# A change to a kernel

A Trainium2 kernel in raw Bass. Each change is traced through the code before it is run; then its result is given, and at the end why.

## The inputs

From the reference program:

~~~python
D_MODEL = 1024
BATCH = 1
SEQ = 256
DEPTH = 1
D_MIX = D_MODEL
D_MLSTM = D_MIX // 2
D_DIFF = D_MIX - D_MLSTM
ML_HEADS = 4
ML_HD = D_MLSTM // ML_HEADS
CONV_W = 4
CHUNK = 128
DA_HEADS = 4
DA_VD = D_DIFF // DA_HEADS
DA_QD = DA_VD // 2
Q_BLOCK = 128
REL_BUCKETS = 32
REL_MAX_DIST = 128
N_GROUPS = 4
EXP_PER_GROUP = 8
N_EXPERTS = N_GROUPS * EXP_PER_GROUP
TOP_K_FINE = 2
D_FF_EXP = 512
EPS = 1e-6
SUBLN_EPS = 1e-5
IN_COLS = 3 * D_MLSTM + 3 * D_DIFF
DEPTH_2 = 2
SSD_D_INNER = D_MODEL
SSD_HEADDIM = 64
SSD_HEADS = SSD_D_INNER // SSD_HEADDIM
SSD_GROUPS = 2
SSD_HPG = SSD_HEADS // SSD_GROUPS
SSD_STATE = 128
SSD_CONV = 4
SSD_CHUNK = 128
SSD_CONV_DIM = SSD_D_INNER + 2 * SSD_GROUPS * SSD_STATE
RET_HEADS = 4
RET_QK_DIM = 128
RET_HEAD_V = D_MODEL // RET_HEADS
RET_CHUNK = 128
ROPE_BASE = 10000.0
ATT_Q_HEADS = 16
ATT_KV_HEADS = 2
ATT_GROUP = ATT_Q_HEADS // ATT_KV_HEADS
ATT_HEAD_DIM = D_MODEL // ATT_Q_HEADS
WINDOW = 128
ATT_BLOCK = 128
N_BRANCH = 3
D_FF = 2816
def setup_inputs(seed=0):
    out = dict(first_inputs(seed))
    for name, value in second_inputs(seed + 1).items():
        if name != "x":
            out[name + "_2"] = value
    return out
def setup_inputs(seed=0):
    import zlib
    import numpy as np
    out = dict(_drawn_inputs(seed))
    spreads = {}
    factors = {'b_rg': 2.87, 'attn_sinks_2': 6.082}
    for name, (base, spread) in spreads.items():
        noise = np.random.default_rng([zlib.crc32(name.encode()), seed]).standard_normal(out[name].shape)
        drawn = base * np.exp(spread * noise) if base else spread * noise
        out[name] = __import__('jax').numpy.asarray(drawn.astype(out[name].dtype))
    for name, factor in factors.items():
        out[name] = (out[name] * factor).astype(out[name].dtype)
    return out
~~~

## The kernel

This version passes the check below. Parts that the changes do not touch are left out, as marked.

~~~python
from contextlib import ExitStack, contextmanager
import math
import concourse.bass as bass
import numpy as np
from concourse import mybir
P = 128
T = 256
TT = T // P
D = 1024
KT = D // P
UNIT = 2048
SLOTS = 6
# ... lines 13 to 15 left out
EXPERTS = 32
GROUPS = 4
PER_GROUP = 8
FE = 512
CAP = 32
PASSES = T // CAP
QUAD = 4
QUADS = EXPERTS // QUAD
# ... lines 24 to 59 left out
    out, at = {}, 0
# ... lines 61 to 70 left out
        assert name not in where, name
# ... lines 72 to 140 left out
MID_SPLIT = (("z.0", "xdt", "xbc.3"), ("z.1", "ro", "rkT.1"), ("z.2", "columns", "dt"), ("z.3", "xdt", "z.0"),
# ... lines 142 to 190 left out
        (b, use), (of, held_use) = self.where[job], self.where[held]
# ... lines 192 to 194 left out
class Units:
    def __init__(self, landed_sems, parts_sem, units, slots, base, parts_base, B, l=None):
        self.landed_sems, self.parts_sem, self.base, self.B, self.l = landed_sems, parts_sem, base, B, l
        self.parts_base, self.slots = parts_base, slots
        self.names = [n for n, _ in units]
        self.ends = dict(units)
        self.index = {n: i for i, n in enumerate(self.names)}
# ... lines 202 to 204 left out
    def slot(self, name):
        return self.slots[self.index[name]]
# ... lines 207 to 209 left out
        return max(j for j, of in enumerate(self.slots) if of == s)
    def landed(self, name):
# ... lines 212 to 216 left out
    def given_back(self, name):
        if self.ends[name] is not None:
            return self.B.filled(self.ends[name])
        n = self.parts_base + self.part[name] + 1
        return self.parts_sem, (n if self.l is None else self.l * len(self.part) + n)
# ... lines 222 to 227 left out
class Flags:
    def __init__(self, make, prefix, per, l=None, before={}):
        self.make, self.prefix, self.per, self.l, self.before = make, prefix, per, l, before
        self.sems, self.raised, self.asked = {}, {}, {}
    def sem(self, name):
        if name not in self.sems:
            self.sems[name] = self.make(f"{self.prefix}{name}")
        return self.sems[name]
    def __getitem__(self, name):
        self.raised[name] = self.raised.get(name, 0) + 1
        return self.sem(name)
    def at(self, name, k=1):
        self.asked[name] = max(k, self.asked.get(name, 0))
        n = k + self.before.get(name, 0)
        assert n > 0, name
        return self.sem(name), (n if self.l is None else self.l * self.per.get(name, 1) + n)
# ... lines 244 to 248 left out
class Progress:
# ... lines 250 to 256 left out
    def sem(self, name):
        if name not in self.loads:
            self.loads[name] = self.make(name)
        return self.loads[name]
    def __getitem__(self, name):
        engine = self.where[name][0]
        self.raised[engine].append(name)
        return self.sems[engine]
    def at(self, name, k=1):
        engine, counts = self.where[name]
        return self.sems[engine], counts[k - 1]
    def settle(self):
        for engine, names in self.flat.items():
            assert self.raised[engine] == names, (engine, self.raised[engine])
class Chain:
    def __init__(self, engine, sem, base=0, per=0, l=None):
        self.engine, self.sem, self.base, self.per, self.l, self.n = engine, sem, base, per, l, 0
    def __call__(self, ins):
        self.n += 1
        n = self.base + self.n
        ins.then_inc(self.sem, 1)
        self.engine.wait_ge(self.sem, n if self.l is None else self.l * self.per + n)
# ... lines 279 to 282 left out
def split(ap, n):
    return ap.rearrange("p (n b) -> p n b", n=n)
class Memory:
    def __init__(self, area):
        self.area, self.at, self.high = area, 0, 0
    def take(self, n):
        ap = self.area[:, self.at:self.at + n]
        self.at += n
        self.high = max(self.high, self.at)
        return ap
def square_sums(act, x, scratch, sums, flag):
    for t in range(TT):
        act.activation(scratch[:, t, :], x[:, t, :], ACT.Square, scale=D ** -0.5, accum_out=sums[:, t:t + 1]).then_inc(flag(), 1)
# ... lines 296 to 329 left out
def project_columns(pe, B, U, ps, ring, job, unit, moving, ready=None):
    B.claim(pe, job)
    pe.wait_ge(*U.landed(unit))
    w = ring[U.slot(unit)].rearrange("p (k n) -> p k n", k=KT)
# ... lines 334 to 340 left out
def project_rows(pe, B, U, ps, ring, jobs, units, held):
    for u, unit in enumerate(units):
        pe.wait_ge(*U.landed(unit))
        w = ring[U.slot(unit)].rearrange("p (k n) -> p k n", k=KT // 2)
        for t in range(TT):
            if u == 0:
                B.claim(pe, jobs[t])
            for k in range(KT // 2):
                kk = u * (KT // 2) + k
                mm = pe.matmul(ps[B.bank(jobs[t])][:], held[:, kk, t * P:(t + 1) * P], w[:, k, :],
                               start=kk == 0, stop=kk == KT - 1)
            if u == 1:
# ... lines 353 to 358 stand in the diff
            wait_too(i)
        before = U.before(i)
        if before is not None:
            sp.wait_ge(*U.given_back(U.names[before]))
        elif U.l is not None:
# ... lines 364 to 371 stand in the diff
    act.wait_ge(F.sem("const_in"), 16)
    def first_unit(name):
        home = HIGH_HOME[name]
        earlier = [n for n in FIRST_SPLIT[:FIRST_SPLIT.index(name)] if HIGH_HOME[n] == home]
        if earlier:
            act.wait_ge(*U.given_back(earlier[-1]))
        act.wait_ge(*U.landed(name))
        act.activation(m.high[home], m.ring[U.slot(name)], ACT.Copy).then_inc(F["unit_hi"], 1)
    def evict(job, dst):
        act.wait_ge(*B.filled(job))
# ... lines 382 to 450 left out
    act.wait_ge(*F.at("ym", 1))
# ... lines 452 to 454 left out
    act.wait_ge(*F.at("ym", 2))
# ... lines 456 to 465 left out
    act.activation(m.junk, m.x[:, 0, :], ACT.Square, scale=D ** -0.5, accum_out=m.ss[:, 0:1]).then_inc(F["n2.ss"], 1)
# ... lines 467 to 469 left out
    act.wait_ge(*F.at("n2.ss"))
    act.activation(m.junk, m.x[:, 1, :], ACT.Square, scale=D ** -0.5, accum_out=m.ss[:, 1:2]).then_inc(F["n2.ss"], 1)
    act.wait_ge(*F.at("lg_max"))
    for t in range(TT):
        act.activation(m.r.eg[:, t, :], m.r.lg[:, t, 0:4], ACT.Exp, bias=m.r.nmg[:, t:t + 1],
                       accum_out=m.r.sg[:, t:t + 1]).then_inc(F["lg_exp"], 1)
    act.wait_ge(*F.at("le_diff"))
    act.activation(m.r.e2, m.r.e2, ACT.Exp).then_inc(F["le_exp"], 1)
# ... lines 478 to 484 left out
def first_pool(pool, step, m, B, F):
    step(pool.memset(m.half, -0.5))
    pool.wait_ge(F.sem("const_in"), 16)
    for t in range(TT):
        pool.wait_ge(*F.at("n1.ss", t + 1))
# ... lines 490 to 494 left out
    for t in range(TT):
        pool.wait_ge(*F.at("n2.ss", t + 1))
        root_of_mean_of(pool, step, m, m.ss, t, F["n2.rstd"])
def first_vector(dve, step, m, ps, B, U, F, M):
    p = m.p
    dve.memset(m.cpad[:, :, 0:3], 0.0).then_inc(F["pad"], 1)
    dve.wait_ge(F.sem("x_in"), 16)
    for t in range(TT):
        dve.wait_ge(*F.at("n1.rstd", t + 1))
        dve.tensor_scalar(m.xn[:, t, :], m.x[:, t, :], m.ss[:, t:t + 1], None, ALU.mult).then_inc(F["n1.xn"], 1)
    def first_unit(name):
        slot = U.slot(name)
        dve.wait_ge(*F.at("unit_hi", FIRST_SPLIT.index(name) + 1))
        dve.tensor_tensor(m.ring_r[slot], m.ring[slot], m.high[HIGH_HOME[name]].bitcast(F32),
                          ALU.subtract).then_inc(F["unit_lo"], 1)
    dve.wait_ge(F.sem("const_in"), 16)
# ... lines 511 to 516 left out
    dve.wait_ge(F.sem("params"), 16)
# ... lines 518 to 522 left out
    dve.tensor_tensor(wroute, wroute, bc(p["g2"], [P, KT, 36]), ALU.mult).then_inc(F["wroute"], 1)
# ... lines 524 to 536 left out
    dve.wait_ge(*B.filled("gates"))
# ... lines 538 to 540 left out
    dve.tensor_scalar(frow[0:4, :], gate[32:36, 0:T], p["bf"][32:36, :], None, ALU.add).then_inc(B.free("gates"), 1)
    dve.wait_ge(*B.drained("gates"))
# ... lines 543 to 639 left out
    def gated(i):
        c = slice(2 * i, 2 * i + 2)
        dve.wait_ge(*B.drained(f"z.{i}"))
        dve.scalar_tensor_tensor(out=m.yT[:, c, :], in0=m.ez[:, c, :], scalar=1.0, in1=m.yT[:, c, :], op0=ALU.add,
                                 op1=ALU.mult).then_inc(F["ym"], 1)
# ... lines 645 to 678 left out
    def normal_rows(t):
        for n in range(2):
            dve.wait_ge(*B.drained(f"out.{n}.{t}"))
        dve.wait_ge(*F.at("n2.rstd", t + 1))
        dve.tensor_scalar(m.xn[:, t, :], m.x[:, t, :], m.ss[:, t:t + 1], None, ALU.mult).then_inc(F["n2.xn"], 1)
    normal_rows(0)
    dve.wait_ge(*F.at("n2.rstd", 2))
# ... lines 686 to 712 left out
def first_tensor(pe, m, ps, B, U, F):
    ident = m.c["ident"]
    ring = m.ring
    pe.wait_ge(F.sem("const_in"), 16)
    turn_rows(pe, B, [f"n1.{i}" for i in range(4)], ps, m.xn, ident, F, "n1")
    def first_unit(name, k):
        pe.wait_ge(*F.at("unit_lo", FIRST_SPLIT.index(name) + 1))
# ... lines 720 to 747 left out
    pe.wait_ge(F.sem("params"), 16)
# ... lines 749 to 768 left out
    mm.then_inc(B.full("gates"), 1)
# ... lines 770 to 891 left out
    def route(t):
        for k in range(KT):
            if k % 2 == 0:
                i = k // 2
                pe.wait_ge(*(F.at(("xcols", "xcols_act")[i % 2], i // 2 + 1) if t == 0 else B.drained(f"n2.{i}")))
# ... lines 897 to 915 left out
def spread_rows(pe, B, ps, job, rows, ident, n, first):
    B.claim(pe, job)
    for k in range(2):
        mm = pe.matmul(ps[B.bank(job)][:, k * T:(k + 1) * T], ident[0:n, first + k:first + k + 1].to_broadcast([n, P]),
                       rows[0:n, :], start=True, stop=True)
    mm.then_inc(B.full(job), 1)
def keep_clock(pe, m, bank, n):
    for _ in range(n):
        pe.matmul(bank[:, 0:T], m.c["ones"][:, 0:P], m.c["ones"], start=True, stop=True)
def route_tensor(pe, m, ps, B, F):
    keep_clock(pe, m, ps[B.bank("n2.2")], 11)
    pe.wait_ge(*F.at("chosen"))
    B.claim(pe, "rank")
    bank, chosen, before, ones = ps[B.bank("rank")], m.r.chosen, m.c["before"], m.c["ones"][:, 0:P]
    pe.matmul(bank[:, 0:32], before, chosen[:, 0, :], start=True, stop=True)
    pe.matmul(bank[:, 32:64], ones, chosen[:, 0, :], start=True, stop=False)
    pe.matmul(bank[:, 32:64], before, chosen[:, 1, :], start=False, stop=True)
    pe.matmul(bank[:, 64:96], ones, chosen[:, 0, :], start=True, stop=False)
    pe.matmul(bank[:, 64:96], ones, chosen[:, 1, :], start=False, stop=True).then_inc(B.full("rank"), 1)
    keep_clock(pe, m, ps[B.bank("n2.2")], 3)
def first_of(dve, step, values, best, prior, out, top):
    n = values.shape[2]
    step(dve.tensor_tensor(out, values, bc(best, [P, TT, n]), ALU.is_equal))
# ... lines 939 to 941 left out
def route_vector(dve, step, m, ps, B, F, M, meanwhile):
    r = m.r
    dve.wait_ge(*B.filled("route"))
    for t in range(TT):
        ins = dve.scalar_tensor_tensor(out=r.lg[:, t, :], in0=ps[B.bank("route")][:, t * 36:(t + 1) * 36],
                                       scalar=m.ss[:, t:t + 1], in1=m.p["broute"], op0=ALU.mult, op1=ALU.add)
    ins.then_inc(B.free("route"), 1)
    dve.wait_ge(*B.drained("route"))
    step(dve.tensor_reduce(r.best1, r.lg[:, :, 0:4], AX.X, ALU.max))
    dve.tensor_scalar(r.nmg, r.best1, -1.0, None, ALU.mult).then_inc(F["lg_max"], 1)
    first_of(dve, step, r.lg[:, :, 0:4], r.best1, m.c["prior4"], r.group, r.best)
    full = [P, TT, GROUPS, PER_GROUP]
    def by_group(rows):
        return rows.rearrange("p t (g j) -> p t g j", g=GROUPS)
    step(dve.tensor_tensor(r.by_group, by_group(r.lg[:, :, 4:36]), bc(r.group, full), ALU.mult))
    step(dve.tensor_reduce(r.le, r.by_group.rearrange("p t g j -> p t j g"), AX.X, ALU.add))
    step(dve.tensor_reduce(r.best1, r.le, AX.X, ALU.max))
    first_of(dve, step, r.le, r.best1, m.c["prior8"], r.hot1, r.best)
    step(dve.scalar_tensor_tensor(out=r.le, in0=r.hot1, scalar=NEG, in1=r.le, op0=ALU.mult, op1=ALU.add))
    step(dve.tensor_reduce(r.best2, r.le, AX.X, ALU.max))
    first_of(dve, step, r.le, r.best2, m.c["prior8"], r.hot2, r.best)
    step(dve.tensor_tensor(r.le, r.hot1, r.hot2, ALU.add))
    dve.tensor_tensor(by_group(r.chosen), bc(r.group, full), r.le.unsqueeze(2).to_broadcast(full),
                      ALU.mult).then_inc(F["chosen"], 1)
    meanwhile()
    dve.tensor_tensor(r.e2, r.best2, r.best1, ALU.subtract).then_inc(F["le_diff"], 1)
    step(dve.memset(r.ranks[:, :, PASSES * EXPERTS:], -1.0))
    dve.wait_ge(*F.at("chosen"))
    dve.wait_ge(*B.filled("rank"))
    bank = ps[B.bank("rank")]
    step(dve.scalar_tensor_tensor(out=r.rank, in0=bank[:, 0:64].rearrange("p (t e) -> p t e", t=TT), scalar=1.0,
                                  in1=r.chosen, op0=ALU.add, op1=ALU.mult))
    dve.tensor_reduce(r.most, bank[:, 64:96], AX.X, ALU.max).then_inc(B.free("rank"), 1)
    step(dve.tensor_scalar(r.ranks[:, :, 0:EXPERTS], r.rank, m.c["first"][:, 0:1], None, ALU.subtract))
    moe_select(dve, m, m.sel, 0).then_inc(M["sel"], 1)
    for t in range(TT):
        ins = dve.tensor_tensor(r.ranks[:, t, EXPERTS:PASSES * EXPERTS].rearrange("p (q e) -> p q e", q=PASSES - 1),
                                r.rank[:, t, :].unsqueeze(1).to_broadcast([P, PASSES - 1, EXPERTS]),
                                bc(m.c["first"][:, 1:], [P, PASSES - 1, EXPERTS]), ALU.subtract)
    step(ins)
    dve.wait_ge(*B.drained("rank"))
    step(dve.tensor_tensor(r.over, bc(r.most, [P, PASSES]), m.c["first"], ALU.is_ge))
    step(dve.tensor_reduce(r.passes, r.over, AX.X, ALU.add))
    dve.tensor_scalar(r.turns_i, r.passes, float(QUADS), None, ALU.mult).then_inc(F["passes"], 1)
    dve.wait_ge(*F.at("lg_exp", 2))
    dve.wait_ge(*F.at("le_exp"))
    step(dve.tensor_scalar(r.w1, r.e2, 1.0, None, ALU.add))
    step(dve.tensor_tensor(r.sg, r.sg, r.w1, ALU.mult))
    step(dve.reciprocal(r.w1, r.sg))
    step(dve.tensor_tensor(r.w2, r.e2, r.w1, ALU.mult))
    step(dve.tensor_tensor(r.hot1, r.hot1, bc(r.w1, [P, TT, PER_GROUP]), ALU.mult))
    step(dve.tensor_tensor(r.hot2, r.hot2, bc(r.w2, [P, TT, PER_GROUP]), ALU.mult))
    step(dve.tensor_tensor(r.hot1, r.hot1, r.hot2, ALU.add))
    step(dve.tensor_tensor(by_group(r.gates[:, :, 0:EXPERTS]), bc(r.group, full), r.hot1.unsqueeze(2).to_broadcast(full),
                           ALU.mult))
    raise_ahead(dve, M, "vector")
    for g in range(2):
        dve.wait_ge(M["gathered"], g + 1)
        gather_columns(dve, m, ps, g).then_inc(M["columns"], 1)
    for t in range(TT):
        ins = dve.tensor_copy(r.gates[:, t, EXPERTS:].rearrange("p (q e) -> p q e", q=PASSES - 1),
# ... lines 1003 to 1030 stand in the diff
    at = turn * QUAD
    cols = m.r.ranks[:, :, bass.ds(at, QUAD)]
    o = out.rearrange("p t (e s) -> p t e s", e=QUAD)
    for t in range(TT):
        ins = dve.tensor_tensor(o[:, t], m.c["slot"].rearrange("p (e s) -> p e s", e=QUAD),
                                bc(cols[:, t, :], [P, QUAD, CAP]), ALU.is_equal)
    return ins
AHEAD = {"vector": ("hidden",) + 3 * ("added",), "scalar": ("rows",), "tensor": ("turned", "hid_turned", "summed")}
def since(n):
    return n + 1
# ... lines 1041 to 1045 left out
def moe_vector(dve, m, ps, M):
    r = m.r
    turns = dve.value_load(r.turns_i[0:1, 0:1], min_val=QUADS, max_val=QUADS * PASSES)
    with dve.Fori(0, turns) as i:
# ... lines 1050 to 1054 left out
        for t in range(TT):
            o = m.selg[:, t].rearrange("p (e s) -> p e s", e=QUAD)
            ins = dve.tensor_tensor(o, o, bc(r.gates[:, t, bass.ds(i * QUAD, QUAD)], [P, QUAD, CAP]), ALU.mult)
        ins.then_inc(M["selg"], 1)
        dve.wait_ge(M["gate_silu"], i + 1)
        dve.wait_ge(M["used"], (i + 1) * LOADS + DOWN_UNIT)
        dve.wait_ge(M["hid_turned"], since(i))
        dve.tensor_tensor(m.hid, m.eg, ps[UP][:], ALU.mult).then_inc(M["hidden"], 1)
# ... lines 1063 to 1070 left out
    return turns
# ... lines 1072 to 1074 left out
def moe_scalar(act, m, ps, M):
    raise_ahead(act, M, "scalar")
    turns = act.value_load(m.r.turns_i[0:1, 0:1], min_val=QUADS, max_val=QUADS * PASSES)
    with act.Fori(0, turns) as i:
        act.wait_ge(M["used"], (i + 1) * LOADS + UP_UNIT)
        act.wait_ge(M["hidden"], since(i))
        act.activation(m.eg, ps[GATE][:], ACT.Silu).then_inc(M["gate_silu"], 1)
# ... lines 1082 to 1086 left out
        for n in range(2):
            act.wait_ge(M["used"], (i + 1) * LOADS + DOWN_UNIT + 4 * (n + 1))
            act.activation(m.ym[:, n * 512:(n + 1) * 512], ps[DOWN + n][:], ACT.Copy).then_inc(M["rows"], 1)
    return turns
# ... lines 1091 to 1098 left out
def moe_tensor(pe, m, ps, F, M, landed):
# ... lines 1100 to 1102 left out
    pe.wait_ge(*F.at("n2.xn", 2))
    moe_gather(pe, m, ps, M)
    pe.wait_ge(*F.at("passes"))
    turns = pe.value_load(m.r.turns_i[0:1, 0:1], min_val=QUADS, max_val=QUADS * PASSES)
    def unit(i, u):
        pe.wait_ge(landed[landing(u)], lands(i, u))
        return split(m.expert_slots[slot_of(u)], QUAD)
    def rows_of(e):
        return slice(e * CAP, (e + 1) * CAP)
    with pe.Fori(0, turns) as i:
        pe.wait_ge(M["hidden"], since(i))
        for first, bank in ((0, GATE), (UP_UNIT, UP)):
            for k in range(KT):
                if bank == GATE and k % 4 == 0:
                    pe.wait_ge(M["columns"], i * 2 + k // 4 + 1)
                w = unit(i, first + k)
                for e in range(QUAD):
                    mm = pe.matmul(ps[bank][rows_of(e), :], m.hc[:, k, rows_of(e)], w[:, e, :], start=k == 0,
                                   stop=k == KT - 1)
                mm.then_inc(M["used"], 1)
# ... lines 1123 to 1136 left out
        def sums(n):
            pe.wait_ge(M["rows"], since(i * 2 + n + 1))
            for t in range(TT):
                if n == 1:
                    pe.wait_ge(M["added"], added_since(i * 4 + t + 1))
                pe.matmul(ps[(SUM, TURN)[t]][:], m.selgT[:, t * P:(t + 1) * P], m.ym[:, n * 512:(n + 1) * 512],
                          start=True, stop=True).then_inc(M["summed"], 1)
        for n in range(2):
            for f in range(4):
                w = unit(i, DOWN_UNIT + n * 4 + f)
                for e in range(QUAD):
                    mm = pe.matmul(ps[DOWN + n][rows_of(e), :], m.hidT[:, f * P + e * CAP:f * P + (e + 1) * CAP],
                                   w[:, e, :], start=f == 0, stop=f == 3)
                mm.then_inc(M["used"], 1)
                if (n, f) == (1, 0):
                    sums(0)
        sums(1)
# ... lines 1154 to 1162 stand in the diff
            load(units[0], quad)
# ... lines 1164 to 1201 stand in the diff
    with sp.Fori(1, turns) as i:
        quad = i % QUADS
        for units in EXPERT_LOADS:
            load_when_read(i, units, bass.ds(quad, 1))
    return turns
BEFORE = {"f1": "f2", "mx": "f1", "f2": "mx"}
def passes_of(stationary, moving):
    return ((stationary[0], moving[0]), (stationary[0], moving[1]), (stationary[1], moving[0]))
def sofar(f, n):
    return n if f == "f2" else 0
def unit_hi(act, m, U, F, names, j, his):
    if j >= len(his):
        act.wait_ge(*U.given_back(names[j - len(his)]))
    act.wait_ge(*U.landed(names[j]))
    act.activation(his[j % len(his)], m.ring[U.slot(names[j])], ACT.Copy).then_inc(F["unit_hi"], 1)
def unit_lo(dve, m, U, F, f, names, j, his):
    slot = U.slot(names[j])
    dve.wait_ge(*F.at("unit_hi", SPLIT_BEFORE[f] + j + 1))
    dve.tensor_tensor(m.ring_r[slot], m.ring[slot], his[j % len(his)].bitcast(F32), ALU.subtract).then_inc(
        F["unit_lo"], 1)
def unit_parts(pe, m, U, F, f, names, j, his, k):
    pe.wait_ge(*F.at("unit_lo", SPLIT_BEFORE[f] + j + 1))
    return [v.rearrange("p (k n) -> p k n", k=k) for v in (his[j % len(his)], m.ring_r[U.slot(names[j])])]
# ... lines 1225 to 1249 left out
def whole_half(pe, B, U, ps, m, job, unit, t, ready=None, between=None):
    pe.wait_ge(*U.landed(unit))
    w = m.ring[U.slot(unit)].rearrange("p (k n) -> p k n", k=KT)
# ... lines 1253 to 1263 left out
def ffn_unit_names(f):
    return [n for n, _ in ffn_units(f)]
# ... lines 1266 to 1285 left out
def ffn_tensor(pe, m, ps, B, U, F, f):
    units = ffn_unit_names(f)
# ... lines 1288 to 1301 left out
    def out_matmuls(parts, kk, n, t):
        job = f"{f}.out.{n}.{t}"
        turns = passes_of([x[:, kk, t * P:(t + 1) * P] for x in (m.hid_r, m.hidlo_r)],
# ... lines 1305 to 1330 left out
def ffn_scalar(act, step, m, ps, B, U, F, f, gain, next_unit, next_columns):
    units = ffn_split_names(f)
# ... lines 1333 to 1354 left out
    if next_unit:
        for j in range(NEXT_UNITS[f]):
            act.wait_ge(*U.given_back(units[len(units) - NEXT_HOME[f] + j]))
# ... lines 1358 to 1381 left out
def bridge_scalar(act, m, ps, B, F, f, next_columns):
    for n, t in OUT_ORDER:
# ... lines 1384 to 1387 left out
        if n == 1:
# ... lines 1389 to 1391 left out
            act.activation(m.xn[:, t, :], m.x[:, t, :], ACT.Square, scale=D ** -0.5,
                           accum_out=m.ss[:, t:t + 1]).then_inc(F[f"{f}.ss"], 1)
def ffn_vector(dve, step, m, ps, B, U, F, f, gain, post, next_unit, next_columns, post_landed=None):
    units = ffn_split_names(f)
# ... lines 1396 to 1438 left out
def bridge_vector(dve, m, ps, B, F, f, post, weight, next_columns):
    def scaled(t):
        dve.wait_ge(*F.at(f"{f}.rstd", t + 1))
        dve.tensor_scalar(m.xn[:, t, :], m.x[:, t, :], m.ss[:, t:t + 1], None, ALU.mult).then_inc(F[f"{f}.xn"], 1)
# ... lines 1443 to 1462 left out
def bridge_pool(pool, step, m, F, f):
    for t in range(TT):
# ... lines 1465 to 1469 left out
        pool.wait_ge(*F.at(f"{f}.ss", t + 1))
# ... lines 1471 to 1483 left out
def mix_tensor(pe, m, ps, B, U, F):
    ident, ring = m.c["ident"], m.ring
# ... lines 1486 to 1499 left out
    def split_rows(jobs, f, units, j, his, held, ready=None):
# ... lines 1501 to 1731 left out
def mid_unit_scalar(act, m, B, U, F, j):
    name, _, read = MID_SPLIT[j]
    act.wait_ge(*B.filled(read))
    act.wait_ge(*U.landed(name))
    act.activation(m.mid_r[j], m.ring[U.slot(name)], ACT.Copy).then_inc(F["unit_hi"], 1)
# ... lines 1737 to 1744 left out
def mix_scalar(act, step, m, ps, B, U, F, next_unit, next_columns):
    lp = m.lp
    def unit(j):
# ... lines 1748 to 1822 left out
    act.activation(m.omean, m.ov, ACT.Copy, scale=-1.0 / T).then_inc(F["o_mean"], 1)
    step(act.activation(m.oshift, m.ov, ACT.Copy, scale=-T ** -1.5))
# ... lines 1825 to 1915 left out
    def end_unit(j):
# ... lines 1917 to 1919 left out
        act.wait_ge(*U.landed(END_SPLIT[j]))
        act.activation(m.ehi_r[j], m.ring[U.slot(END_SPLIT[j])], ACT.Copy).then_inc(F["unit_hi"], 1)
# ... lines 1922 to 1951 left out
    at = 2 * ((i + 2) % 4)
# ... lines 1953 to 1978 left out
def mix_vector(dve, step, m, ps, B, U, F, next_unit, next_columns):
    lp = m.lp
    def unit(j):
# ... lines 1982 to 2033 left out
    for at in (32, 64, 96):
# ... lines 2035 to 2187 left out
    dve.tensor_scalar(m.srs, ps[B.bank("ssum")][:, 0:T], 1.0 / D, EPS, ALU.mult, ALU.add).then_inc(B.free("ssum"), 1)
# ... lines 2189 to 2226 left out
    bridge_vector(dve, m, ps, B, F, "mx", m.post[:, 0:D], 1.0, next_columns)
    for j in range(NEXT_UNITS["mx"]):
        next_unit(j)
LAYER_PER = {f"{f}.{n}": k for f in ("f1", "mx", "f2")
             for n, k in (("ss", 2), ("rstd", 2), ("xn", 2), ("pss", 4), ("prstd", 2), ("x", 2))}
# ... lines 2232 to 2238 left out
LAYER_BEFORE = {f"f2.{n}": 2 for n in ("pss", "prstd", "x", "ss", "rstd", "xn")}
DVE_STEPS, ACT_STEPS, POOL_STEPS = 121, 3, 19
def lay_out(sb, both):
    m = type("Views", (), {})()
    m.x = sb("x", [P, TT, D], F32)[:]
    m.half = sb("minus_half", [P, 8], F32)[:]
    m.ss = sb("sums", [P, TT], F32)[:]
    m.pr = sb("post_roots", [P, TT], F32)[:]
    m.halves = split(sb("half_sums", [P, 2 * TT], F32)[:], 2)
    at, n = offsets(CONST)
    m.const = sb("const", [P, n], F32)
# ... lines 2250 to 2261 stand in the diff
                                sb_f32r("work_parts", 2 * FT * T + 2 * KT * T + HI_BUFFERS * UNIT))
    m.mh_r = rows_r.rearrange("p (t k n) -> p t k n", t=TT, k=KT)
    m.hT, m.hrows, m.hT_r = split(hT, KT), split(hT, TT), split(hT_r, KT)
    m.ring, m.ring_r = ([v[:, s * UNIT:(s + 1) * UNIT] for s in range(SLOTS)] for v in (ring, ring_r))
    S = Memory(area)
# ... lines 2267 to 2277 stand in the diff
    m.p = {k: m.first_area[:, o:o + w] for k, (o, w) in first.items()}
    m.gcols = m.p["g2"]
# ... lines 2280 to 2296 stand in the diff
    assert at >= first["wmq"][0] and low_at + 2 * UNIT <= W.at
    m.high = {"L": area_r[:, low_at:low_at + UNIT], "M": area_r[:, low_at + UNIT:low_at + 2 * UNIT],
              "P": area_r[:, at:at + n], "R": rows_r}
    m.xlo_first_r = split(rows_r, KT)
    m.yhi_first_r = m.hT_r
# ... lines 2302 to 2315 stand in the diff
    rows_low = [rest.take(T) for _ in range(3)]
    assert rest.at <= UNIT
    halves = [[split(slot[:, i * 1024:(i + 1) * 1024], 4) for i in range(2)] for slot in area_slots]
    (mq, mk), (qd, kd) = halves[1], halves[2]
    m.dp = [v.rearrange("p (c h k) -> p c h k", c=2, h=H1) for v in (area_slots[4][:, 0:1024], area_slots[3])]
    v, vd = halves[5]
    m.cols = {"mq": mq, "mk": mk, "qd": qd, "kd": kd, "v": v, "vd": vd}
    m.cv, m.ez = [split(W.take(4 * T), 4) for _ in range(2)]
    m.frow = rows_low + [W.take(T) for _ in range(3)]
    me = W.take(H1 * 3 * P)
    m.me = split(me, H1)
    m.gcol, m.em = W.take(16), W.take(8)
    m.daT = split(W.take(3 * 4 * P), 3)
    m.xT = split(area[:, W.at:W.at + KT * T], KT)
    hm, hsq, yd = [W.take(8 * P) for _ in range(3)]
    dsq = me[:, 0:8 * P]
    m.hm, m.hsq, m.ydh, m.dsqh = [split(v, 8) for v in (hm, hsq, yd, dsq)]
    m.yd, m.dsq = split(yd, TT), split(dsq, TT)
    yT = W.take(KT * T)
# ... lines 2335 to 2341 stand in the diff
    m.hid_r, m.hidlo_r, m.both_r = split(R.take(FT * T), FT), split(R.take(FT * T), FT), split(R.take(KT * 2 * T), KT)
    m.whi_r = [shared_r[0], shared_r[1], hT_r, shared_r[2]]
    W.at = R.at
    m.fe = [W.take(T) for _ in range(2)]
    m.hfull = split(W.take(KT * T), KT)
    assert W.at <= total - kept
    W = Memory(area)
    R = Memory(area_r)
    R.at = HI_BUFFERS * UNIT
    m.mhi_r = [shared_r[2], shared_r[0], shared_r[1]]
    m.mhlo_r = R.take(KT * T).rearrange("p (t k n) -> p t k n", t=TT, k=KT)
    m.sumlo_r = split(area_r[:, 2 * UNIT:3 * UNIT], KT)
    m.ylo_r = [split(area_r[:, i * UNIT:(i + 1) * UNIT], KT) for i in (0, 1)]
    m.ehi_r = [hT_r if i is None else area_r[:, i * UNIT:(i + 1) * UNIT] for i in END_HOME]
    rt, zT, xdt, _ = [W.take(KT * T) for _ in range(4)]
    al = W.take(ATT_H * 2 * P)
# ... lines 2358 to 2362 left out
    m.al = [split(early_scores, ATT_H), split(al, ATT_H)]
    m.rT = rt.rearrange("p (n h t) -> p n h t", n=2, h=RET_H)
    m.yret = split(rt, KT)
    rv = W.take(TT * D)
    m.rv, m.aq, m.osqh = split(rv, TT), split(rv, KT), split(rv, 8)
    m.wdt_r = [area_r[:, W.at + 1024 + i * P:W.at + 1024 + (i + 1) * P] for i in range(2)]
    rw = W.take(RET_H * 3 * P)
    m.rw, m.akv = split(rw, RET_H), rw[:, 0:512]
    conv = W.take(CONV_T * (T + 3) + CONV_T * T)
# ... lines 2372 to 2376 left out
    m.yhi_r = [split(area_r[:, turned_at + i * UNIT:turned_at + (i + 1) * UNIT], KT) for i in range(2)]
    homes = {"rT": area_r[:, 0:UNIT], "xdt": area_r[:, 2 * UNIT:3 * UNIT], "ro": area_r[:, 4 * UNIT:5 * UNIT],
             "rg": area_r[:, 5 * UNIT:6 * UNIT], "aq": area_r[:, 6 * UNIT:7 * UNIT],
             "sw": area_r[:, turned_at:turned_at + UNIT], "columns": hT_r}
    m.mid_r = [homes[home] for _, home, _ in MID_SPLIT]
    m.sg = m.xc[:, 4:12, :]
    m.zT = split(zT, KT)
    m.xdt, m.ysum = split(xdt, TT), split(xdt, KT)
    turned = W.take(KT * T)
# ... lines 2386 to 2390 left out
    m.dcol, m.acol, m.hbg = W.take(64), W.take(1), W.take(24)
    m.ov, m.omean, m.oshift = [W.take(8) for _ in range(3)]
    m.amax, m.asum, m.asink = W.take(32), W.take(32), W.take(32)
    assert W.at <= total - kept, (W.at, total - kept)
    return m
def build(nc, x, const, first, second, layer, post, post2, normf, w_first, w_experts, w_layers, out):
    with ExitStack() as ctx:
        def sb(name, shape, dt):
            return ctx.enter_context(nc.sbuf_tensor(name, shape, dt))
        def sem(name):
            return ctx.enter_context(nc.semaphore(name))
        @contextmanager
        def both(dt):
            with ExitStack() as own:
                yield lambda name, n: own.enter_context(nc.sbuf_tensor(name, [P, n], dt))[:]
        m = lay_out(sb, both)
        ps = [ctx.enter_context(nc.psum_tensor(f"bank{b}", [P, 512], F32)) for b in range(BANKS)]
        full = [sem(f"bank{b}_full") for b in range(BANKS)]
        free = [sem(f"bank{b}_read") for b in range(BANKS)]
        landed = [sem(f"slot{s}_landed") for s in range(SLOTS)]
        parts = sem("unit_parts_read")
        F = Progress(sem, FIRST_ORDER)
        B1 = Banks(full, free, FIRST_JOBS, [0] * BANKS)
        U1 = Units(landed, parts, FIRST_UNITS, FIRST_SLOTS, [0] * SLOTS, LAYER_PARTS, B1)
        M = {n: sem(f"moe_{n}") for n in ("sel", "selg", "gathered", "columns", "used", "gate_silu", "dve_step", "hidden",
                                          "turned", "selgT", "hid_turned", "hidT", "rows", "summed", "added")}
        gained = sem("gained_rows")
        flags = {}
        first_layer = Flags(lambda n: flags[n] if n in flags else flags.setdefault(n, sem(n)), "b_", {})
        steps = {n: sem(f"{n}_step") for n in ("pool", "act", "dve")}
        layer_loads, table_loads, post_loads, post2_loads = [sem(n) for n in ("layer_loads", "table_loads", "post_loads",
                                                                              "post2_loads")]
        experts_landed = [sem(f"expert_slot{u}_landed") for u in range(EXPERT_SLOTS)]
        def layer_parts(l):
            B = Banks(full, free, LAYER_JOBS, B1.after(), l)
            U = Units(landed, parts, LAYER_UNITS, LAYER_SLOTS, *U1.after(), B, l)
            G = Flags(lambda n: flags[n] if n in flags else flags.setdefault(n, sem(n)), "b_", LAYER_PER, l, LAYER_BEFORE)
            return B, U, G
        raised = [{} for _ in range(LAYERS)]
        def close(G):
            for n, k in G.raised.items():
                raised[G.l][n] = raised[G.l].get(n, 0) + k
        block = ctx.enter_context(nc.Block())
        @block.sync
# ... lines 2435 to 2448 stand in the diff
                close(G)
            G = layer_parts(LAYERS - 1)[2]
            sp.wait_ge(*G.at("f2.x", 2))
            sp.dma_start(out.rearrange("b (t p) d -> p (b t) d", p=P), m.x).then_inc(F.sem("x_in"), 16)
            sp.wait_ge(F.sem("x_in"), 32)
        @block.gpsimd
        def _(pool):
            first = Chain(pool, steps["pool"])
            first_pool(pool, first, m, B1, F)
            pool.wait_ge(*F.at("passes"))
            pool.dma_start(m.normf, normf.to_broadcast([P, D])).then_inc(table_loads, 16)
            pool.dma_start(m.layer_area, layer[0]).then_inc(layer_loads, 16)
            for t in range(TT):
                root, mean = m.ss[:, t:t + 1], m.pr[:, t:t + 1]
                pool.wait_ge(*first_layer.at("f2.pss", t + 1))
                root_of_mean_of(pool, first, m, m.ss, t, first_layer["f2.prstd"])
                pool.wait_ge(*first_layer.at("f2.prstd", t + 1))
                pool.wait_ge(*first_layer.at("f2.ss", t + 1))
                for _ in range(2):
                    first(pool.tensor_tensor(mean, mean, root, ALU.mult))
                root_of_mean_of(pool, first, m, m.pr, t, first_layer["f2.rstd"])
            pool.wait_ge(*first_layer.at("f2.x", 2))
            pool.dma_start(m.post, post[0].to_broadcast([P, 2 * D])).then_inc(post_loads, 16)
            pool.dma_start(m.second_area, second).then_inc(table_loads, 16)
            for l in range(LAYERS):
                B, U, G = layer_parts(l)
                def load_gain():
                    pool.dma_start(m.post2, post2[l].to_broadcast([P, D])).then_inc(post2_loads, 16)
                def load_next():
                    pool.dma_start(m.layer_area, layer[l + 1]).then_inc(layer_loads, 16)
                    pool.dma_start(m.post, post[l + 1].to_broadcast([P, 2 * D])).then_inc(post_loads, 16)
                step = Chain(pool, steps["pool"], first.n, POOL_STEPS, l)
                layer_pool(pool, m, B, G, step, load_gain, load_next)
                assert step.n == POOL_STEPS, step.n
# ... lines 2483 to 2485 left out
        @block.scalar
        def _(act):
            first = Chain(act, steps["act"])
            first_scalar(act, first, m, ps, B1, U1, F)
            act.wait_ge(*F.at("passes"))
            turns = moe_scalar(act, m, ps, M)
            for t in range(TT):
                act.wait_ge(M["added"], turns * 4 + 2 + t)
                act.activation(m.spare[t], m.x[:, t, :], ACT.Square, scale=D ** -0.5,
                               accum_out=m.ss[:, t:t + 1]).then_inc(first_layer["f2.pss"], 1)
                act.wait_ge(*first_layer.at("f2.pss", t + 1))
                act.wait_ge(gained, t + 1)
                act.activation(m.spare[t], m.xn[:, t, :], ACT.Square, scale=D ** -0.5,
                               accum_out=m.pr[:, t:t + 1]).then_inc(first_layer["f2.ss"], 1)
# ... lines 2500 to 2509 left out
            for l in range(LAYERS):
                B, U, G = layers[l]
                step = Chain(act, steps["act"], first.n, ACT_STEPS, l)
# ... lines 2513 to 2520 left out
                assert step.n == ACT_STEPS, step.n
            for _, _, G in layers:
                close(G)
        @block.vector
        def _(dve):
            first = Chain(dve, steps["dve"])
            first_vector(dve, first, m, ps, B1, U1, F, M)
            dve.wait_ge(*F.at("passes"))
            turns = moe_vector(dve, m, ps, M)
            dve.wait_ge(table_loads, 16)
            for t in range(TT):
                dve.wait_ge(M["added"], turns * 4 + 2 + t)
                dve.tensor_tensor(m.xn[:, t, :], m.x[:, t, :], m.normf, ALU.mult).then_inc(gained, 1)
# ... lines 2534 to 2541 left out
            for t in range(TT):
                dve.wait_ge(gained, t + 1)
                dve.wait_ge(*first_layer.at("f2.prstd", t + 1))
                dve.tensor_scalar(m.x[:, t, :], m.xn[:, t, :], m.ss[:, t:t + 1], None, ALU.mult).then_inc(first_layer["f2.x"], 1)
# ... lines 2546 to 2570 left out
        def _(pe):
# ... lines 2572 to 2596 left out
def on_few(v, at=0):
# ... lines 2598 to 2607 left out
def row_unit_pairs(w):
    return w.reshape(2, 4, P, w.shape[1] // 512, 512).transpose(3, 0, 2, 1, 4).reshape(-1, P, UNIT)
def deep_units(w):
    return w.reshape(-1, 2, P, D).transpose(0, 2, 1, 3).reshape(-1, P, UNIT)
# ... lines 2612 to 2615 left out
def kernel(**inputs):
    import concourse.bacc as bacc
    from concourse.bass_utils import run_bass_kernel_spmd as run
    a = {k: np.asarray(v) for k, v in inputs.items()}
# ... lines 2620 to 2622 left out
    arrays["const"] = pack(CONST, {
        "ident": ident, "mask": np.where(q[:, None] <= q[None, :], 0, NEG).astype(np.float32),
        "ones": np.ones((P, T), np.float32), "before": (q[:, None] < q[None, :]).astype(np.float32),
        "slot": rows(np.tile(np.arange(CAP, dtype=np.float32), QUAD)),
        "first": rows(1 + CAP * np.arange(PASSES, dtype=np.float32)),
# ... lines 2628 to 2631 left out
    wr = np.concatenate([a["w_rg"][0], a["w_re"][0].reshape(D, EXPERTS)], axis=1)
    wgate = np.zeros((12, P, GATE_ROWS), np.float32)
    wgate[:, :, 0:4], wgate[:, :, 32:36] = np.split(a["w_mgate"][0].reshape(12, P, 8), 2, axis=2)
    arrays["first"] = pack(FIRST, {
        "g2": cols(a["norm2_g"]),
# ... lines 2637 to 2642 left out
        "wmq": a["w_mq"][0].transpose(1, 0, 2).reshape(P, 512), "wmk": a["w_mk"][0].transpose(1, 0, 2).reshape(P, 512),
# ... lines 2644 to 2651 left out
    arrays["second"] = pack(SECOND, {
# ... lines 2653 to 2656 left out
    perm = np.arange(D).reshape(2, 8, ATT_D).transpose(1, 0, 2).ravel()
    layers, weights = [], []
    for l in range(LAYERS):
# ... lines 2660 to 2671 left out
        def gated(w_in):
            return column_units(w_in.reshape(D, 2, FT, P).transpose(0, 2, 1, 3).reshape(D, 2 * FF))
        branch = a["w_branch_2"][l]
        pairs = []
        for b in range(3):
            pairs += [column_units(gate[:, b * D:(b + 1) * D]), column_units(branch[b] if b < 2 else branch[b][perm])]
# ... lines 2678 to 2683 left out
    arrays["w_layers"] = np.stack(weights)
    gains = [np.concatenate([a["mix_post_g_2"][l], a["ffn1_post_g_2"][l]]) for l in range(LAYERS)]
    arrays["post"] = np.stack(gains + gains[-1:]).reshape(LAYERS + 1, 1, 2 * D)
    arrays["post2"] = a["ffn2_post_g_2"].reshape(LAYERS, 1, D)
    arrays["normf"] = a["normf_g"].reshape(1, D)
    c, v, z, qd, kd, vd = (a["w_in"][0][:, i * 512:(i + 1) * 512] for i in range(6))
    arrays["w_first"] = np.concatenate([column_units(w) for w in (c, v, qd, kd, vd, z)]
                                       + [row_unit_pairs(a["w_out"][0])[[0, 2, 1, 3]]], axis=0)
    up = [a[n][0].reshape(QUADS, QUAD, KT, P, FE).transpose(0, 2, 3, 1, 4).reshape(QUADS, KT, P, UNIT)
          for n in ("w_eg", "w_eu")]
# ... lines 2694 to 2700 stand in the diff
        v = np.ascontiguousarray(arrays[name])
        feed[f"in_{name}"] = v
        args.append(nc.dram_tensor(f"in_{name}", v.shape, mybir.dt.from_np(v.dtype), kind="ExternalInput").ap())
    args.append(nc.dram_tensor("out", (1, T, D), F32, kind="ExternalOutput").ap())
    build(nc, *args)
    return run(nc, [feed], core_ids=[0]).results[0]["out"]
~~~

## The check

Each version is built for the chip and then run in the instruction-level simulator with its race detector on. The run must end, and the outputs must be finite and agree with the reference within bounds. A version can fail by a data race, a semaphore race, a deadlock, NaN or inf, wrong values, a read of memory that it has not written, or a refusal by the build. The simulator fills memory that was never written with NaN and refuses most reads of bytes that still belong to an earlier tile.

## Change 1, to the kernel above

~~~diff
--- before.py
+++ after.py
@@ -353,6 +353,10 @@
                 mm.then_inc(B.full(jobs[t]), 1)
             elif t == TT - 1:
                 mm.then_inc(U.parts_sem, 1)
+def expert_load(sp, m, landed, experts, u, quad):
+    block = [u in units for units in BLOCKS].index(True)
+    at = BLOCKS[block].index(u) * UNIT
+    sp.dma_start(m.expert_slots[slot_of(u)], experts[quad, block, :, at:at + UNIT]).then_inc(landed[landing(u)], 16)
 def load_units(sp, U, ring, source, ring_read=None, after_first=None, wait_too=None):
     for i, name in enumerate(U.names):
         if wait_too:
@@ -364,8 +368,8 @@
             name_before = U.names[U.last(U.slots[i])]
             sp.wait_ge(*(U.given_back_by_layer_before(name_before) if U.ends[name_before] is None else ring_read))
         sp.dma_start(ring[U.slots[i]], source(i)).then_inc(U.landed_sems[U.slots[i]], 16)
-        if i == 2 and after_first is not None:
-            after_first()
+        if after_first is not None and i in after_first:
+            after_first[i]()
 def first_scalar(act, step, m, ps, B, U, F):
     act.wait_ge(F.sem("x_in"), 16)
     square_sums(act, m.x, m.xn, m.ss, lambda: F["n1.ss"])
@@ -1003,28 +1007,32 @@
                               r.gates[:, t, 0:EXPERTS].unsqueeze(1).to_broadcast([P, PASSES - 1, EXPERTS]))
     step(ins)
 GATE, UP, GATHER, TURN, SUM, DOWN = 0, 1, 2, 4, 5, 6
-EXPERT_SLOTS = 19
-SHARED_FROM = 2
+EXPERT_SLOTS = 22
+PAIRED_SLOTS = 20
+SECOND_IN = {12: 2, 13: 3}
 UP_UNIT, DOWN_UNIT, LOADS = KT, 2 * KT, 3 * KT
-TOGETHER = [(u, u + 1) for u in range(0, 16, 2)] + [(19, 20), (21, 22)]
-EXPERT_LOADS = sorted(TOGETHER + [(16,), (17,), (18,), (23,)])
-BLOCKS = TOGETHER + [(16, 17), (18, 23)]
+TOGETHER = [(u, u + 1) for u in range(0, 22, 2)]
+EXPERT_LOADS = sorted(TOGETHER + [(22,), (23,)])
+BLOCKS = TOGETHER + [(22, 23)]
 assert sorted(u for block in BLOCKS for u in block) == list(range(LOADS))
 def slot_of(u):
-    return u if u < EXPERT_SLOTS else u - EXPERT_SLOTS + SHARED_FROM
+    return SECOND_IN[u] if u in SECOND_IN else u if u < min(SECOND_IN) else u - len(SECOND_IN)
+def first_in(slot):
+    return [u for u in range(LOADS) if slot_of(u) == slot][0]
 def shared(u):
-    return SHARED_FROM <= slot_of(u) <= SHARED_FROM + LOADS - EXPERT_SLOTS
+    return slot_of(u) in SECOND_IN.values()
 def landing(u):
     slot = slot_of(u)
-    return slot - slot % 2 if slot < 16 else slot
+    return slot - slot % 2 if slot < PAIRED_SLOTS else slot
 def lands(turn, u):
-    if slot_of(u) >= 16:
+    if slot_of(u) >= PAIRED_SLOTS:
         return (turn + 1) * 16
-    return (turn * 2 + (3 if u >= EXPERT_SLOTS else 2) if shared(u) else turn + 2) * 16
+    return (turn * 2 + (3 if u in SECOND_IN else 2) if shared(u) else turn + 2) * 16
 def read_by(u):
-    if u >= EXPERT_SLOTS:
-        return LOADS + slot_of(u) + 1
-    return (u + EXPERT_SLOTS - SHARED_FROM if u in range(SHARED_FROM, SHARED_FROM + LOADS - EXPERT_SLOTS) else u) + 1
+    if u in SECOND_IN:
+        return LOADS + SECOND_IN[u] + 1
+    second = [v for v, slot in SECOND_IN.items() if slot == slot_of(u)]
+    return (second[0] if second else u) + 1
 def read_out(turn, units):
     return turn * LOADS + max(read_by(u) for u in units)
 def moe_select(dve, m, out, turn):
@@ -1154,9 +1162,7 @@
 def moe_loads(sp, m, B, U, F, M, landed, experts):
     sp.sem_inc(M["used"], LOADS)
     def load(u, quad):
-        block = [u in units for units in BLOCKS].index(True)
-        at = BLOCKS[block].index(u) * UNIT
-        sp.dma_start(m.expert_slots[slot_of(u)], experts[quad, block, :, at:at + UNIT]).then_inc(landed[landing(u)], 16)
+        expert_load(sp, m, landed, experts, u, quad)
     def load_when_read(turn, units, quad):
         sp.wait_ge(M["used"], read_out(turn, units))
         if len(units) == 1:
@@ -1164,38 +1170,41 @@
         else:
             sp.dma_start(m.expert_pairs[slot_of(units[0]) // 2], experts[quad, BLOCKS.index(units)]).then_inc(
                 landed[landing(units[0])], 16)
+    def fill(*slots):
+        for slot in slots:
+            load(first_in(slot), 0)
+    def fill_after(unit):
+        sp.wait_ge(*U.given_back(unit))
+        fill(U.slot(unit))
     sp.wait_ge(*B.filled("ds1.1.1"))
     sp.wait_ge(*B.filled("ms.3"))
-    for u in (6, 7, 8):
-        load(u, 0)
+    fill(6, 7, 8)
     sp.wait_ge(*B.filled("daT.2"))
-    for u in (9, 10):
-        load(u, 0)
+    fill(9, 10)
     sp.wait_ge(*B.filled("vdtok.1"))
-    load(11, 0)
-    def load_after(unit):
-        sp.wait_ge(*U.given_back(unit))
-        load(U.slot(unit), 0)
-    load_after("z.0")
+    fill(11)
+    fill_after("z.0")
     sp.wait_ge(*F.at("d_var"))
-    load(13, 0)
+    fill(13)
     sp.wait_ge(*B.filled("hT.1"))
-    load(14, 0)
-    load_after("z.1")
+    fill(14)
+    fill_after("z.1")
     sp.wait_ge(*F.at("ym", 2))
-    load(12, 0)
+    fill(12)
     sp.wait_ge(*B.filled("ydT.1"))
-    load(15, 0)
+    fill(15)
     sp.wait_ge(*F.at("y_lo", 3))
-    load(16, 0)
+    fill(16)
     for unit in OUT_SPLIT:
-        load_after(unit)
+        fill_after(unit)
         if unit == "out.1.0":
-            load(18, 0)
+            fill(21)
     sp.wait_ge(*B.filled("route"))
-    load(17, 0)
+    fill(20)
+    sp.wait_ge(*F.at("n2.ss", 2))
+    fill(17)
     for units in EXPERT_LOADS:
-        if units[0] >= EXPERT_SLOTS:
+        if units[0] in SECOND_IN:
             load_when_read(0, units, 0)
     sp.wait_ge(*F.at("passes"))
     turns = sp.value_load(m.r.turns_i[0:1, 0:1], min_val=QUADS, max_val=QUADS * PASSES)
@@ -2250,12 +2259,13 @@
     m.c = {k: m.const[:, o:o + w] for k, (o, w) in at.items()}
     second, n_second = offsets(SECOND)
     layer, n_layer = offsets(LAYER)
-    kept = n_second + n_layer + 3 * D
-    total = 33684
+    kept = n_second
+    total, n_tail = 33064, 4704
     m.turns = sb("turns", [P, 1], I32)[:]
     with both(F32) as sb_f32:
         m.xn = split(sb_f32("rows", TT * D), TT)
         hT, ring, area = sb_f32("columns", KT * T), sb_f32("ring", SLOTS * UNIT), sb_f32("work", total)
+        tail = sb_f32("tail", n_tail)
     with both(F32R) as sb_f32r:
         rows_r = sb_f32r("rows_parts", TT * D)
         hT_r, ring_r, area_r = (sb_f32r("columns_parts", KT * T), sb_f32r("ring_parts", SLOTS * UNIT),
@@ -2267,11 +2277,12 @@
     S.at = total - kept
     m.second_area = S.take(n_second)
     m.s = {k: m.second_area[:, o:o + w] for k, (o, w) in second.items()}
+    S = Memory(tail)
+    S.at = n_tail - n_layer - 3 * D
     m.post, m.post2 = S.take(2 * D), S.take(D)
-    early_scores = area[:, S.at - 2 * D:S.at]
+    early_scores = tail[:, S.at - 2 * D:S.at]
     m.layer_area = S.take(n_layer)
     m.lp = {k: m.layer_area[:, o:o + w] for k, (o, w) in layer.items()}
-    m.normf = m.post2
     W = Memory(area)
     first, n_first = offsets(FIRST)
     m.first_area = W.take(n_first)
@@ -2280,17 +2291,26 @@
     r = m.r = type("Routing", (), {})()
     def t2(n):
         return split(W.take(TT * n), TT)
-    r.lg, r.eg, r.group, r.le, r.hot1, r.hot2 = t2(36), t2(4), t2(4), t2(8), t2(8), t2(8)
-    r.by_group = W.take(TT * 32).rearrange("p (t g j) -> p t g j", t=TT, g=GROUPS)
-    r.chosen, r.rank = t2(32), t2(32)
-    r.gates, r.ranks = t2(PASSES * EXPERTS), t2(PASSES * EXPERTS + QUAD)
-    r.best, r.best1, r.best2, r.nmg, r.sg, r.e2, r.w1, r.w2 = [W.take(2) for _ in range(8)]
-    r.most, r.passes, r.over = W.take(1), W.take(1), W.take(PASSES)
+    gates_at = first["wmq"][0]
+    r.gates = split(area[:, gates_at:gates_at + TT * PASSES * EXPERTS], TT)
+    assert TT * PASSES * EXPERTS == first["wmq"][1]
+    m.normf = area[:, gates_at - D:gates_at]
+    assert gates_at - D >= first["g2"][1]
+    r.ranks = t2(PASSES * EXPERTS + QUAD)
     r.turns_i = m.turns
     m_low_at = W.at
     m.sel, m.selg, m.selgT = t2(QUAD * CAP), t2(QUAD * CAP), W.take(T)
     m.hc = split(W.take(KT * P), KT)
     m.eg, m.hid, m.hidT, m.ym = W.take(FE), W.take(FE), W.take(4 * P), W.take(D)
+    C = Memory(m.ym)
+    def c2(n):
+        return split(C.take(TT * n), TT)
+    r.lg, r.eg, r.group, r.le, r.hot1, r.hot2 = c2(36), c2(4), c2(4), c2(8), c2(8), c2(8)
+    r.by_group = C.take(TT * 32).rearrange("p (t g j) -> p t g j", t=TT, g=GROUPS)
+    r.chosen, r.rank = c2(32), c2(32)
+    r.best, r.best1, r.best2, r.nmg, r.sg, r.e2, r.w1, r.w2 = [C.take(2) for _ in range(8)]
+    r.most, r.passes, r.over = C.take(1), C.take(1), C.take(PASSES)
+    assert C.at <= D
     low_at = m_low_at
     m.ylo_first_r = split(area_r[:, low_at:low_at + KT * T], KT)
     at, n = first["bias"][0] + first["bias"][1] - UNIT, UNIT
@@ -2302,14 +2322,16 @@
     dp1_at = W.at + 3 * UNIT
     m.high["D"] = area_r[:, dp1_at:dp1_at + UNIT]
     area_slots = [W.take(UNIT) for _ in range(SLOTS, 2 * SLOTS)]
-    late_slots = [area[:, W.at + i * UNIT:W.at + (i + 1) * UNIT] for i in range(5)]
-    m.expert_slots = m.ring + area_slots + late_slots + [hT, area[:, at:at + UNIT]]
+    late_slots = [area[:, W.at + i * UNIT:W.at + (i + 1) * UNIT] for i in range(6)]
+    tail_slots = [tail[:, i * UNIT:(i + 1) * UNIT] for i in range(2)]
+    m.expert_slots = m.ring + area_slots + late_slots + tail_slots + [hT, area[:, at:at + UNIT]]
     slots_at = W.at - SLOTS * UNIT
     m.expert_pairs = [ring[:, i * 2 * UNIT:(i + 1) * 2 * UNIT] for i in range(SLOTS // 2)] \
-        + [area[:, slots_at + i * 2 * UNIT:slots_at + (i + 1) * 2 * UNIT] for i in range(5)]
+        + [area[:, slots_at + i * 2 * UNIT:slots_at + (i + 1) * 2 * UNIT] for i in range(6)] + [tail[:, 0:2 * UNIT]]
     m.spare = [area_slots[2][:, i * D:(i + 1) * D] for i in range(TT)]
-    assert W.at + 5 * UNIT <= total - n_layer - D
-    m.junk = area[:, W.at + 5 * UNIT:W.at + 5 * UNIT + D]
+    assert W.at + 6 * UNIT <= total and 2 * UNIT <= n_tail - n_layer
+    in_first = W.at + 6 * UNIT
+    m.junk = area[:, in_first - D:in_first]
     rest = Memory(area_slots[0])
     m.cpad = split(rest.take(4 * (T + 3)), 4)
     m.lamj = rest.take(128)
@@ -2335,7 +2357,7 @@
     m.yT = split(yT, KT)
     m.vtok, m.vdtok = split(yd, TT), split(yT[:, 4 * T:], TT)
     m.dmax, m.dsum, m.den, m.hv, m.dv, m.lam = [W.take(n) for n in (16, 16, 8, 8, 8, 5)]
-    assert W.at <= total, W.at
+    assert W.at <= in_first - D, W.at
     W = Memory(area)
     R = Memory(area_r)
     shared_r = [R.take(UNIT) for _ in range(HI_BUFFERS)]
@@ -2435,14 +2457,18 @@
         def _(sp):
             sp.dma_start(m.x, x.rearrange("b (t p) d -> p (b t) d", p=P)).then_inc(F.sem("x_in"), 16)
             sp.dma_start(m.const[:], const).then_inc(F.sem("const_in"), 16)
+            def fill_free():
+                for slot in (18, 19):
+                    expert_load(sp, m, experts_landed, w_experts, first_in(slot), 0)
             load_units(sp, U1, m.ring, lambda i: w_first[i],
-                       after_first=lambda: sp.dma_start(m.first_area, first).then_inc(F.sem("params"), 16))
+                       after_first={2: lambda: sp.dma_start(m.first_area, first).then_inc(F.sem("params"), 16),
+                                    SLOTS - 1: fill_free})
             turns = moe_loads(sp, m, B1, U1, F, M, experts_landed, w_experts)
-            sp.wait_ge(M["used"], turns * LOADS + SHARED_FROM)
+            sp.wait_ge(M["used"], turns * LOADS + 2)
             sp.sem_inc(F.sem("const_in"), 1)
             def last_experts(i):
-                if i == SHARED_FROM:
-                    sp.wait_ge(M["used"], turns * LOADS + EXPERT_SLOTS + SLOTS - SHARED_FROM)
+                if i == min(SECOND_IN.values()):
+                    sp.wait_ge(M["used"], turns * LOADS + max(SECOND_IN) + 1)
             for l in range(LAYERS):
                 B, U, G = layer_parts(l)
                 load_units(sp, U, m.ring, lambda i: w_layers[l, i], G.at("f2.pss", 0), None, last_experts if l == 0 else None)
@@ -2694,7 +2720,7 @@
     down = a["w_ed"][0].reshape(QUADS, QUAD, 4, P, 2, 512).transpose(0, 4, 2, 3, 1, 5).reshape(QUADS, KT, P, UNIT)
     units = np.concatenate(up + [down], axis=1)
     arrays["w_experts"] = np.stack([np.concatenate([units[:, u] for u in block], axis=2) for block in BLOCKS], axis=1)
-    nc = bacc.Bacc("TRN2", target_bir_lowering=False, num_devices=1)
+    nc = bacc.Bacc("TRN2", target_bir_lowering=False, num_devices=1, dynamic_dma_scratch_size=1024)
     order = ("x", "const", "first", "second", "layer", "post", "post2", "normf", "w_first", "w_experts", "w_layers")
     feed, args = {}, []
     for name in order:
~~~

### Trace

1. Hunks in order.
 - `expert_load` is lifted out of `moe_loads`. `load_units` takes a dict of callbacks by unit index.
 - Expert slots go from 19 to 22. Units 12 and 13 become second users of slots 2 and 3. `landing`, `lands` and `read_by` follow.
 - `moe_loads` fills by slot and adds slot 17 behind `n2.ss` 2. Slots 20 and 21 take the roles of old 17 and 18.
 - `lay_out`: `work` becomes 33064 floats, and a new `tail` of 4704 holds `post`, `post2`, `layer_area` and slots 18 and 19. `r.gates` moves onto `wmq`, `m.normf` to the 1024 floats before it, the routing scratch into `m.ym`, and `m.junk` to the end of slot 17.
 - `build`: slots 18 and 19 load after unit 5, and the end waits change. `kernel`: `dynamic_dma_scratch_size=1024`.

2. Slot map. `slot_of`: 0..11 map to themselves, 12 to 2, 13 to 3, and 14..23 to 12..21. `m.expert_slots` has 6 ring + 6 area + 6 late + 2 tail + hT + bias = 22 entries. `expert_pairs` has 3 + 6 + 1 = 10. Pair (20,21) gives slot 18, index 9, `tail[:, 0:2 * UNIT]`; pair (12,13) gives index 1, ring slots 2 and 3. These match the single views. `BLOCKS` holds 11 pairs plus (22,23), 24 units, so the assertion holds and `w_experts` is packed from the same list.

3. Is every slot filled once for turn 0? 18, 19; 6, 7, 8; 9, 10; 11; z.0; 13; 14; z.1; 12; 15; 16; the `OUT_SPLIT` units and 21; 20; 17. The ring members come from `U.slot(unit)`. The table of `OUT_SPLIT` is left out, but the loop still runs over it and ring slots 0..5 keep units 0..5 as first users.

4. Landing counts. Slots 16 and 17 share semaphore 16, and 18 and 19 share 18: two single loads give 32, and `lands(0, 20)` = 2*16 = 32. Pair 2: the first two loads give 32, units 12 and 13 raise it to 48 = `lands(0, 12)`, turn 1 units 2 and 3 to 64 = (2+2)*16, and its second use to 80. Slots 20 and 21: 16, then 32. Could the third load help meet the wait for 32? It is issued only at `used` >= `read_by(13)` = 24+3+1 = 28, after unit 3 is read. No increments mix.

5. Reuse. `used` starts at 24. Turn 1, units (0,1): 24+2 = 26, both read in turn 0. Units (2,3): 24+14 = 38, after unit 13 of turn 0 (24+14). Units (12,13) in turn 1: 24+28 = 52 = 48+4, after unit 3 of turn 1. Units (14,15): 24+16 = 40. A middle turn 4 has the same form: (2,3) waits for 96+14 = 110 = 24+3*24+14. The last single, 23, waits for turn*24+24.
   Can SP block PE? The wait before (12,13) needs unit 3, whose load is issued earlier in the sorted list. Before it has read unit 3, PE waits for no load queued behind that wait. No cycle.

6. End of the MoE. For slots 0 and 1, `turns * LOADS + 2` is the last turn's unit 1. For slot 2 onward, turns*24+14 is unit 13, which also covers slots 3, 4 and 5. The ring is free before each layer load.

7. Early loads of 18 and 19 go to `tail[0:4096]`. The assertion `2 * UNIT <= n_tail - n_layer` keeps `layer_area` clear of them, so its DMA at `passes` is disjoint. `post` overlaps those slots, but the pool waits for `f2.x` 2 first, behind all `added` counts and so all expert reads. `post2` and `early_scores` are used only in the layers. Tail bytes are written before PE reads them.

8. Late area, relative to its start: cv, ez to 2048; frow 768 and me 1536 to 4352; 24 to 4376; daT to 5912; hm, hsq, yd to 8984; yT to 11032; 61 more to 11093. `in_first - D` is 11264, so the assertion holds. Slot 17 is 10240..12288: the yT tail, the small vectors and junk. Its fill follows `B.filled("route")` (yT has gone through the output product) and `n2.ss` 2, the second junk write on ACT. Both kinds of earlier access are ordered.

9. Routing scratch in `m.ym`: 136+64+128+16+10 = 354 floats, under 1024. Offset 3328 from `low_at` puts it in `high["M"]` (2048..4096). Is M still read when `r.lg` is written? DVE first waits for `B.filled("route")`, and PE issues route after the output products that read the high parts. At the other end ACT writes `m.ym` only after `used` reaches the down units, which need `hidden` from `moe_vector`, after `route_vector` on DVE. ACT's own `e2` and `sg` work is earlier. The loops use only `ranks`, `gates` and `turns`, which are outside `ym`.

10. `m.normf`. The DMA overwrites parameters after `passes`. `wroute` went through route, and `broute` is read by DVE before `passes`. `gcols` is excluded by `gates_at - D >= first["g2"][1]`, g2 being the first packed entry as printed. DVE reads normf after `table_loads` 16. The next overwrite, the layer's high part at area 0, comes from ACT, whose printed code has already waited for `gained` 1 and 2. DVE's read is ordered before it.

11. `r.gates` on `wmq`: 2*256 = 512 equals its width. The mLSTM projection is finished. Slot 21 starts at bias end - 2048, and the assertion only requires >= `wmq` start. Does it overlap gates? Non-first-area items sum to 520+768+1024+1536+1024+24576 = 29448, so n_first <= 3616. With wmk 512 and a bias of three causal blocks (3*4*128 = 1536), the slot starts exactly at wmq+512 and is disjoint; with a 1024-wide bias it would overlap. FIRST's widths are left out, so this stays open. The three-block form agrees with `me` and `daT`.

12. SBUF bytes per partition: rows 2048 + columns 2048 + ring 12288 + work 33064 + tail 4704 = 54152 floats = 216608; x 8192; small tiles about 68; together 224868. The Trainium skill's SBUF page gives 224 KiB active with a 16 KiB descriptor scratch; with 1024 instead, about 228,200 remain, leaving a little over 3,200 bytes, a little over 800 floats, for const. The visible entries are ident 128, mask 128, ones 256, before 128, slot 128, first 8 = 776, plus `prior4` and `prior8`, about 788. It fits unless the hidden lines exceed about 20 floats. The f32r work view, 21504 floats, is shorter than `work`.

13. The small scratch serves pool DMAs only: normf, layer, post, post2 and second, plain row copies of about 128 runs. The skill does not say how 1 KiB limits them. SP loads are HWDGE and do not use that ring.

14. Weighing. Counts, reuse and ordering close. The riskiest new access that the lines settle is slot 17 over yT and junk, closed by `sp.wait_ge(*F.at("n2.ss", 2))` after the route wait. The open points are the gates and slot 21 layout (wrong values or a race if they overlap) and the close space total (a refusal). The printed lines show no fault; the forecast is a pass.

Verdict before the run: it passes the check (chance of passing: 75 in 100).

### Result

The version passed the check. It also gave the right result on a Trainium2 chip.

## Why change 1 passed

A near version failed with a data race:

~~~text
RaceCondition: Single-core race (core 0)
WRITE(work) without proper synchronization with prior op WRITE(work) which is Activation instruction #82, but this WRITE is only synchronized with Activation instructions through #81. The current op is SDMA packets on HWDGE queue of SP (qSPDynamicHW) engines 0,1,2,3,4,5,6,7,8,9,10,11,12,13,14,15 (#39 on engine 0).
Prior Instruction I-1139 : ACT Activation wait:S[first_act]>=52 out=[dt.float32@work_set+32035:[[33064, 128], [1, 1024]], dt.float32@sums_set+1:[[2, 128], [1, 1]]] in=[dt.float32@x_set+1024:[[2048, 128], [1, 1024]], 0, 0.03125, 0] func=ActivationFunctionType.Square  update:S[first_act]++1
[cut]
~~~

From that version to this one:

~~~diff
--- before.py
+++ after.py
@@ -1201,5 +1201,7 @@
             fill(21)
     sp.wait_ge(*B.filled("route"))
-    fill(17, 20)
+    fill(20)
+    sp.wait_ge(*F.at("n2.ss", 2))
+    fill(17)
     for units in EXPERT_LOADS:
         if units[0] in SECOND_IN:
~~~

The change places `m.junk` in the last 1024 floats of expert slot 17. ACT writes that buffer twice, as the full output of the two `ACT.Square` activations that raise `n2.ss`, and SP later loads an expert unit over it. The rule is in the message: a DMA write needs an ordering after every earlier write of the same bytes.

The wait on `B.filled("route")` did not supply one for the second activation. In the near version `fill(17, 20)` followed that wait directly. Its message names I-1139, Activation #82, with `out` at `work_set+32035` for 1024 floats and input `x_set+1024`: the second square sum. SP's write was ordered only through #81. The message prints no address for the DMA, but it is a write of `work`; slot 20 is `hT`, outside `work`, and slot 17 is the only expert slot that overlaps those 1024 floats, so the load of slot 17 is the partner.

The passing version loads slot 20 first and puts `sp.wait_ge(*F.at("n2.ss", 2))` before `fill(17)`. That increment sits on the second activation itself, so its write is complete. The other old uses of slot 17 are the tail of `yT` and the small vectors after it; the passing run shows no race on them. The chip run also gave the right result.

The trace in hindsight. The forecast was right. Step 8 decided it: it placed junk at 11264..12288 inside slot 17 at 10240..12288 and closed it with the `n2.ss` 2 wait, as step 14 repeats. The message agrees: 32035 - 11264 = 20771, and 20771 + 12288 = 33059, within `total` 33064. The counts 38, 52 and 110, the 354 scratch floats and the 224868 bytes recount. Step 9 on route following the output products, step 11 on the widths in `FIRST`, and step 12 on the hidden part of `const` rested on left-out lines. The pass settles step 12's space doubt. It shows no harmful overlap in step 11 and no trouble from the small scratch in step 13, for this kernel.

To carry over. When a prefetch slot is laid over a scratch buffer, list every writer of that scratch, including activations run only for `accum_out`, and check that the DMA waits for the last of them; a wait on another engine's later job may cover only the earlier ones.
